# A change to a kernel

A Trainium2 kernel in Tile. Each change is traced through the code before it is run; then its result is given, and at the end why.

## The inputs

From the reference program:

~~~python
D_MODEL = 1024
BATCH = 1
SEQ = 256
DEPTH = 1
CONV_A_WIDTH = 512
CONV_A_K = 3
DN_HEADS = 8
DN_DK = 128
DN_DV = 128
DN_CONV_K = 5
CHUNK = 64
DN_QK = DN_HEADS * DN_DK
DN_VW = DN_HEADS * DN_DV
N_BRANCH = 2
D_FF = 2816
N_MOD = 9
EPS = 1e-6
SPLIT_SIZES = (
    CONV_A_WIDTH,
    CONV_A_WIDTH,
    CONV_A_WIDTH,
    2 * DN_QK + DN_VW,
    DN_VW,
    4 * DN_HEADS,
    N_BRANCH * D_MODEL,
)
IN_COLS = sum(SPLIT_SIZES)
SPLIT_OFFSETS = tuple(int(v) for v in np.cumsum(SPLIT_SIZES)[:-1])
DEPTH_2 = 2
N_MIXERS = 2
N_ATTN_LAYERS = (DEPTH_2 + 1) // 2
N_MLSTM_LAYERS = DEPTH_2 // 2
DA_HEADS = 8
DA_HEAD_DIM = 64
DA_V_DIM = 2 * DA_HEAD_DIM
DA_PROJ = 3 * DA_HEADS * 2 * DA_HEAD_DIM
Q_BLOCK = 128
REL_BUCKETS = 32
REL_MAX_DIST = 128
ML_HEADS = 4
ML_V_DIM = D_MODEL // ML_HEADS
ML_QK_DIM = ML_V_DIM // 2
ML_CHUNK = 64
CONV_WIDTH = 4
ML_QK_WIDTH = 2 * ML_HEADS * ML_QK_DIM
ML_V_WIDTH = ML_HEADS * ML_V_DIM
D_FF_2 = 4 * D_MODEL
_drawn_inputs = setup_inputs
def setup_inputs(seed=0):
    out = dict(first_inputs(seed))
    for name, value in second_inputs(seed + 1).items():
        if name != "x":
            out[name + "_2"] = value
    return out
def setup_inputs(seed=0):
    import zlib
    import numpy as np
    out = dict(_drawn_inputs(seed))
    spreads = {}
    factors = {'norm_ffn1': 4.169,
     'dn_norm': 8.0,
     'norm_ffn2': 7.014,
     'attn_lambda_q1_2': 8.0,
     'mlstm_norm_2': 2.844,
     'mlstm_b_i_2': 64.0,
     'mlstm_conv_b_2': 33.446,
     'mlstm_head_norm_2': 3.848}
    for name, (base, spread) in spreads.items():
        noise = np.random.default_rng([zlib.crc32(name.encode()), seed]).standard_normal(out[name].shape)
        drawn = base * np.exp(spread * noise) if base else spread * noise
        out[name] = __import__('jax').numpy.asarray(drawn.astype(out[name].dtype))
    for name, factor in factors.items():
        out[name] = (out[name] * factor).astype(out[name].dtype)
    return out
~~~

## The kernel

This version passes the check below. Parts that the changes do not touch are left out, as marked.

~~~python
from collections import deque
from contextlib import ExitStack
import numpy as np
import concourse.bass as bass
import concourse.tile as tile
from concourse import mybir
from concourse._compat import with_exitstack
F32 = mybir.dt.float32
F32R = mybir.dt.float32r
I32 = mybir.dt.int32
AF = mybir.ActivationFunctionType
ALU = mybir.AluOpType
AX = mybir.AxisListType
PSUM = bass.MemoryType.PSUM
P = 128
D = 1024
S = 256
KT = D // P
EPS = 1e-6
DFF = 2816
# ... lines 21 to 27 stand in the diff
NRAW1 = 5
NSLOT1 = 4
NFIRST = 7
def _plan(stages):
    plan = []
    if "ffn1" not in stages:
        for v in range(9):
            plan += [("ada", "w_ada", "ada", (v, k)) for k in range(0, KT, 2)]
    def cols(name, c0, c1):
        plan.append(("w", name, "cols", (c0, c1)))
    def rows(name, k0, tag="w"):
        plan.append((tag, name, "rows", (k0,)))
    def ada(v):
        return [("ada", "w_ada", "ada", (v, k)) for k in range(0, KT, 2)]
    def ffn(nm, extra=()):
        extra = deque(extra)
        n0 = 0
        if nm == "ffn1":
            n0 = NFIRST
            for n in range(0, NFIRST - 3, 2):
                rows(f"w_{nm}_down", n)
        for n in range(n0, NFF):
            cols(f"w_{nm}_up", n * P, DFF + n * P)
            if n % 2 == 1 and n >= 3:
                rows(f"w_{nm}_down", n - 3)
            if extra and n >= 2:
                plan.append(extra.popleft())
        rows(f"w_{nm}_down", NFF - 2)
        assert not extra
    def mlp(l):
        for n in range(0, NFF2, 2):
            cols(f"mlp_w1_2[{l}]", n * P, (n + 1) * P)
            if n >= 2:
                rows(f"mlp_w2_2[{l}]", n - 2)
        rows(f"mlp_w2_2[{l}]", NFF2 - 2)
    if "ffn1" in stages:
        sc, sh = ([("adac", "w_ada", "adac", (v, j)) for j in range(KT // 2)] for v in (1, 0))
        a, b = ([("w", "w_ffn1_up", "kmaj", (2 * j, n0, n1)) for j in range(KT // 2)] for n0, n1 in FIRST)
        plan += [sc[0], sh[0], a[0]]
        for j in range(1, KT // 2):
            plan += [sc[j], b[j - 1], sh[j], a[j]]
        plan.append(b[-1])
        ffn("ffn1", ada(2) + ada(4) + ada(3))
    if "mixer" in stages:
        z0 = 4608
        for i in range(0, NLATE, 2):
            cols("w_in", z0 + i * P, z0 + (i + 1) * P)
        pend = deque(ada(5) + ada(7) + ada(6) if "ffn1" in stages else [])
        def spare():
            if pend:
                plan.append(pend.popleft())
        for hp in range(4):
            for r in (1, 0, 2):
                c0 = 1536 + r * 1024 + hp * 256
                cols("w_in", c0, c0 + P)
        for i in range(NLATE, 8, 2):
            cols("w_in", z0 + i * P, z0 + (i + 1) * P)
            spare()
# ... lines 86 to 92 stand in the diff
            cols("w_in", c0, c0 + P)
            spare()
            if i == 6:
                for n in range(0, 8, 4):
                    plan.append(("w", "w_a_out", "k4", (n * P,)))
        for i in range(0, 8, 2):
            c0 = 5664 + i * P
            cols("w_in", c0, c0 + P)
            spare()
        for i in range(0, 8, 2):
# ... lines 103 to 109 stand in the diff
        for i in range(0, 8, 2):
            cols("attn_w_in_2", i * P, (i + 1) * P)
            cols("attn_w_in_2", D + i * P, D + (i + 1) * P)
            plan.append(("w", "attn_w_in_2", "wide", (2 * D + i * P,)))
        for i in range(0, 8, 2):
            rows("attn_w_out_2", i)
    if "mlp0" in stages:
        mlp(0)
    if "mlstm" in stages:
        for h in range(4):
            cols("mlstm_w_in_2", h * P, 512 + h * P)
            plan.append(("w", "mlstm_w_in_2", "wide", (D + 2 * h * P,)))
        for i in range(0, 8, 2):
            cols("mlstm_w_in_2", 2 * D + i * P, 2 * D + (i + 1) * P)
        for i in range(0, 8, 2):
            rows("mlstm_w_out_2", i)
    if "mlp1" in stages:
        mlp(1)
    return plan
def _chunk(w, how, at):
    if how == "cols":
        return np.concatenate(
            [w[:, c:c + P].reshape(KT, P, P).transpose(1, 0, 2).reshape(P, D) for c in at], 1)
    if how == "wide":
        return w[:, at[0]:at[0] + 2 * P].reshape(KT, P, 2 * P).transpose(1, 0, 2).reshape(P, 2 * D)
    if how == "k4":
        return w[:, at[0]:at[0] + 4 * P].reshape(4, P, 4, P).transpose(1, 2, 0, 3).reshape(P, 2 * D)
    if how == "rows":
        return w[at[0] * P:(at[0] + 2) * P].reshape(2, P, D).transpose(1, 0, 2).reshape(P, 2 * D)
    if how == "ada":
        v, k = at
        return w[k * P:(k + 2) * P, v * D:(v + 1) * D].reshape(2, P, D).transpose(1, 0, 2).reshape(P, 2 * D)
    if how == "kmaj":
        k, n0, n1 = at
        t = np.stack([w[k * P:(k + 2) * P, c + n * P:c + (n + 1) * P].reshape(2, P, P)
                      for n in range(n0, n1) for c in (0, DFF)], 2)
        t = t.transpose(1, 0, 2, 3).reshape(P, -1)
        return np.concatenate([t, np.zeros((P, 2 * D - t.shape[1]), t.dtype)], 1)
    if how == "adac":
        v, j = at
        c = v * D + j * S
        return w[:, c:c + S].reshape(KT, P, S).transpose(1, 0, 2).reshape(P, 2 * D)
    raise ValueError(how)
def _fm(v):
    v = np.asarray(v).reshape(-1)
    return np.ascontiguousarray(v.reshape(-1, P).T)
def _rep(v):
    v = np.asarray(v).reshape(1, -1)
    return np.broadcast_to(v, (P, v.shape[1]))
def _pad(v):
    v = np.asarray(v)
    out = np.zeros((P, v.shape[1]), v.dtype)
    out[:v.shape[0]] = v
    return out
def _vectors(i):
    out = {}
    out["b_ada"] = _fm(i["b_ada"])
    for n in ("norm_ffn1", "norm_mix", "norm_ffn2", "norm_final", "attn_norm_2", "mlstm_norm_2",
              "mlp_norm_2", "final_norm_2", "dn_norm", "attn_subln_2", "mlstm_conv_b_2",
              "mlstm_head_norm_2"):
        out[n] = _fm(i[n])
    for n in ("conv_a", "conv_dn", "mlstm_conv_w_2"):
        w = np.asarray(i[n])[0]
        out[n] = w.reshape(w.shape[0], -1, P).transpose(2, 1, 0).reshape(P, -1)
    out["a_log"] = np.concatenate([_rep(i["a_log_fwd"]), _rep(i["a_log_bwd"])], 1)
    out["dt_bias"] = np.concatenate([_rep(i["dt_bias_fwd"]), _rep(i["dt_bias_bwd"])], 1)
    out["lam"] = np.concatenate([_rep(i[f"attn_lambda_{n}_2"]) for n in ("q1", "q2", "k1", "k2")], 1)
    out["rel"] = _pad(np.asarray(i["rel_bias_2"]))
    out["rel"][32] = 1.0
    out["b_if"] = _pad(np.stack([np.asarray(i["mlstm_b_i_2"])[0], np.asarray(i["mlstm_b_f_2"])[0]], 1))
    return out
def _t5_bucket(dist):
    n = np.maximum(dist, 0).astype(np.int64)
    d = np.maximum(n, 1).astype(np.float32)
    large = 16 + (np.log(d / np.float32(16)) / np.float32(np.log(128 / 16)) * np.float32(16)).astype(np.int32)
    return np.where(n < 16, n, np.minimum(large, 31))
def _constants():
    f = np.float32
    out = {}
    r = np.arange(P)
# ... lines 190 to 211 left out
class Stream:
    NRAW, NSLOT, AHEAD = 3, 3, 2
# ... lines 214 to 226 left out
    def load(self, c):
        nc = self.k.nc
        while self.loaded <= min(c, len(self.plan) - 1):
            _, _, how, at = self.plan[self.loaded]
# ... lines 231 to 238 left out
    def prep(self):
# ... lines 240 to 249 left out
        if kind == "ada":
# ... lines 251 to 257 left out
            if kt == KT - 1:
                self.todo.append((self.used + 1, v, self.acc))
        else:
# ... lines 261 to 268 left out
            self.ready.append((hi, lo, (name, how, at, half)))
# ... lines 270 to 283 left out
    def reduce(self, now=False):
        while self.todo and (now or self.todo[0][0] < self.used):
            _, v, acc = self.todo.popleft()
# ... lines 287 to 290 left out
    def next(self, name, ahead=AHEAD):
        self.fill(ahead + 1)
        hi, lo, what = self.ready.popleft()
        assert what[0] == name, (what, name)
        self.used += 1
        self.reduce()
        return hi, lo
class Kern:
    def __init__(self, ctx, tc, arg, voff, coff, plan, stages):
# ... lines 300 to 307 left out
        self.st = Stream(self, plan)
# ... lines 309 to 330 left out
    def unit(self, name):
        w = self.st.next(name)
# ... lines 333 to 355 left out
    def later(self, n, fn):
        self.lag.append([n, fn])
    def flush(self, all=False):
        now, self.lag = self.lag, []
        for e in now:
            e[0] -= 1
            if e[0] > 0 and not all:
                self.lag.append(e)
            else:
                e[1]()
    def tick(self, n=1):
        for _ in range(n):
            for g in list(self.side):
                try:
                    next(g)
# ... lines 371 to 377 left out
    def rsqrt(self, out, x, n, sh=None):
# ... lines 379 to 383 left out
        for _ in range(3):
# ... lines 385 to 397 left out
    def ada_cols(self, npe, ps=None):
        nc = self.nc
        raw, (v, j) = self.st.take()
        raw = raw.rearrange("p (k c) -> p k c", k=KT)
        acc = self.first.tile([P, 2, S], F32, tag="acc", name="acc1", bufs=2)
        for k in range(npe):
            a, c = acc[:, k % 2], self.cact[:, k:k + 1]
            if k < 2:
                nc.vector.tensor_scalar(a, raw[:, k], c, None, op0=ALU.mult)
            else:
                nc.vector.scalar_tensor_tensor(a, raw[:, k], c, a, op0=ALU.mult, op1=ALU.add)
        if ps is None:
            ps = self.first_ps
        ps = ps[:, 4 * j + 2 * v:4 * j + 2 * v + 2]
        m = self.mods[:, v * KT + 2 * j:v * KT + 2 * j + 2]
        def products():
            for i in range(2):
                s = slice(i * P, (i + 1) * P)
                for k in range(npe, KT):
                    nc.tensor.matmul(ps[:, i:i + 1], lhsT=raw[:, k, s], rhs=self.cact[:, k:k + 1],
                                     start=i == 0 and k == npe, stop=False, skip_group_check=True)
        def sums():
            for i in range(2):
                for e in range(2):
                    nc.tensor.matmul(ps[:, i:i + 1], lhsT=acc[:, e, i * P:(i + 1) * P], rhs=self.ones,
                                     start=npe == KT and e == 0, stop=e == 1, skip_group_check=npe < KT)
        def out():
            nc.vector.tensor_tensor(m, ps, self.vec("b_ada", v * KT + 2 * j, 2), op=ALU.add)
        return products, sums, out
# ... lines 427 to 446 left out
    def first_products(self, done):
        name = "w_ffn1_up"
        st = self.st
        banks = [[self.acc2() for _ in range(4)], [self.up2() for _ in range(3)]]
        accs = [[b[:, i] for b in bs for i in range(2)] for bs in banks]
        def part(g, kt, mid=()):
            wh, wl = st.next(name, 0)
# ... lines 454 to 463 left out
        self.first_ada[0][2]()
        t = self.first_t(0)
        _, sums, out = self.first_ada[1]
        sums()
        st.fill(1)
        out()
        st.fill(2)
        self.first_x(t)()
        for j in range(KT // 2):
            more = j < KT // 2 - 1
            if more:
                products, sums, out = self.ada_cols(NDVE)
            st.fill(3)
            part(0, 2 * j)
            if more:
# ... lines 479 to 482 left out
                products, sums, out = self.ada_cols(NDVE)
            else:
                st.fill(5)
# ... lines 486 to 488 left out
            st.fill(2)
            part(1, 2 * j, (products, sums) if more else ())
            if more:
                st.fill(2)
                out()
                st.fill(3)
                self.first_x(t)()
            else:
                self.flush()
            part(1, 2 * j + 1)
    def mod(self, v):
        return self.mods[:, v * KT:(v + 1) * KT]
    def sq_start(self):
        self.ssum = self.work.tile([P, 2, S], F32, tag="ssum", name="ssum", bufs=1)
    def sq_add(self, j):
        nc = self.nc
        h = self.h[:, 2 * j:2 * j + 2]
        if j == 0:
            nc.scalar.activation(self.ssum, h, AF.Square)
            return
        sq = self.work.tile([P, 2, S], F32, tag="sq", name="sq", bufs=2)
        nc.scalar.activation(sq, h, AF.Square)
        nc.gpsimd.tensor_tensor(self.ssum, self.ssum, sq, op=ALU.add)
    def norm_sum(self):
        nc = self.nc
        if self.sqs is not None:
            return self.norm_sum2()
        ps = self.up()
        for b in range(2):
            for i in range(2):
                nc.tensor.matmul(ps[:, b:b + 1], lhsT=self.ssum[:, i, b * P:(b + 1) * P], rhs=self.ones,
                                 start=i == 0, stop=i == 1)
        m = self.small.tile([P, 2], F32, tag="nm", name="nm")
        nc.vector.tensor_scalar(m, ps[:, 0:2], 1.0 / D, EPS, op0=ALU.mult, op1=ALU.add)
        self.rtok = self.work.tile([P, 2], F32, tag="rtok", name="rtok")
        self.rsqrt(self.rtok, m, 2)
    def norm_sum2(self):
        nc = self.nc
        ps = self.up()
        for b in range(2):
            for k in range(KT):
                nc.tensor.matmul(ps[:, 2 * b:2 * b + 2], lhsT=self.sqs[k // 2][:, k % 2, b * P:(b + 1) * P],
                                 rhs=self.wsq[:, k], start=k == 0, stop=k == KT - 1)
        m = self.small.tile([P, 2, 2], F32, tag="nm2", name="nm2")
        r = self.work.tile([P, 2, 2], F32, tag="rtok2", name="rtok2", bufs=1)
        nc.vector.tensor_scalar(m, ps[:, 0:4].rearrange("p (b k) -> p k b", b=2), 1.0 / D, None, op0=ALU.mult)
        nc.vector.tensor_scalar(m[:, 0], m[:, 0], EPS, None, op0=ALU.add)
        nc.vector.scalar_tensor_tensor(m[:, 1], m[:, 0], EPS, m[:, 1], op0=ALU.mult, op1=ALU.add)
        self.rsqrt(r.rearrange("p a b -> p (a b)"), m.rearrange("p a b -> p (a b)"), 4)
        self.rtok1, self.rtok = r[:, 0], r[:, 1]
    def spread(self, ps, tok, c0=0):
        for b in range(2):
            self.nc.tensor.matmul(ps[:, c0 + b * P:c0 + (b + 1) * P],
                                  lhsT=tok[:, b:b + 1].to_broadcast([P, P]), rhs=self.const("ident"),
                                  start=True, stop=True)
    def norm_spread(self):
        ps = self.up()
        self.spread(ps, self.rtok)
        self.rs = self.work.tile([P, S], F32, tag="rs", name="rs", bufs=1)
        self.nc.scalar.copy(self.rs, ps)
        if self.sqs is not None:
            ps = self.up()
            self.spread(ps, self.rtok1)
            self.r1 = self.r1_tile
            self.nc.scalar.copy(self.r1, ps)
            self.sqs = None
    def new_x(self):
        self.xh = self.xpool.tile([P, KT, S], F32R, tag="xh", name="xh")
        self.xl = self.xpool.tile([P, KT, S], F32R, tag="xl", name="xl")
        return self.xh, self.xl
    def wide_x(self, es, s):
        p = self.xwp = es.enter_context(self.tc.tile_pool(name="xw", bufs=1, side="right"))
        x = [p.tile([P, KT, SX], F32R, name=n) for n in ("xwh", "xwl")]
        s = s.unsqueeze(2).to_broadcast([P, KT, 2])
        self.nc.scalar.copy(x[0][:, :, S:], s)
        self.nc.vector.tensor_sub(x[1][:, :, S:], s, x[0][:, :, S:].bitcast(F32))
        return x
    def x_late(self, j, a, x):
        nc = self.nc
        for k in (2 * j, 2 * j + 1):
            nc.scalar.mul(x[0][:, k, :S], self.h[:, k], a[:, k:k + 1])
        def low():
            for k in (2 * j, 2 * j + 1):
                nc.vector.scalar_tensor_tensor(x[1][:, k, :S], self.h[:, k], a[:, k:k + 1],
                                               x[0][:, k, :S].bitcast(F32), op0=ALU.mult, op1=ALU.subtract)
        self.later(1, low)
    def x_full(self, a, s):
        nc = self.nc
# ... lines 577 to 584 stand in the diff
                nc.vector.scalar_tensor_tensor(t[k], self.h[:, k], a[:, k:k + 1], self.rs,
                                               op0=ALU.mult, op1=ALU.mult)
            for k in ks:
                nc.scalar.activation(x[0][:, k], t[k], AF.Identity, bias=s[:, k:k + 1])
            def low(ks=ks, t=t):
                for k in ks:
                    nc.vector.scalar_tensor_tensor(x[1][:, k], t[k], s[:, k:k + 1], x[0][:, k].bitcast(F32),
                                                   op0=ALU.add, op1=ALU.subtract)
            self.later(1, low)
            yield
    def late_bias(self, ps):
        b = self.small.tile([P, 1], F32, tag="lbias", name="lbias", bufs=8)
        self.nc.vector.tensor_copy(b, ps[:, S:S + 1])
        return b
    def mod_gain(self, v, norm):
        a = self.small.tile([P, KT], F32, tag="gain", name="gain")
        self.nc.vector.scalar_tensor_tensor(a, self.mod(v), 1.0, self.vec(norm), op0=ALU.add, op1=ALU.mult)
        return a
    def late(self):
        self.held, self.groups = deque(), 0
    def group(self, fn):
        self.groups += 1
        self.held.append(fn)
        if self.groups == 1:
            self.norm_sum()
        elif self.groups == 2:
            self.norm_spread()
        if self.groups >= 2:
            while self.held:
                self.held.popleft()()
    def down_start(self):
        self.accs = [self.acc2() for _ in range(KT // 2)]
        self.acc = [self.accs[n // 2][:, n % 2] for n in range(KT)]
    def down(self, name, kts, first, last, xs, end=None):
        if not last:
            for i, (xh, xl) in enumerate(xs):
                wh, wl = self.unit(name)
                for n in range(KT):
                    s = slice(n * P, (n + 1) * P)
# ... lines 624 to 630 stand in the diff
            for i, (xh, xl) in enumerate(xs):
                self.mm3(self.acc[n], w[i][0][:, s], w[i][1][:, s], xh, xl, False, i == len(xs) - 1)
            if n % 2:
                end(n // 2)
        self.flush(True)
    def end_step(self, gate, late):
        nc = self.nc
        double = isinstance(late, tuple) and late[0] == "double"
        if double:
            _, late, x = late
            self.sqs = []
        elif late is not None:
            late, x = late
        if not double:
            self.sq_start()
        def end(j):
            ks = (2 * j, 2 * j + 1)
            if gate is None:
                nc.vector.tensor_tensor(self.h[:, 2 * j:2 * j + 2], self.accs[j], self.h[:, 2 * j:2 * j + 2],
                                        op=ALU.add)
            else:
                for k in ks:
                    nc.vector.scalar_tensor_tensor(self.h[:, k], self.acc[k], gate[:, k:k + 1], self.h[:, k],
                                                   op0=ALU.mult, op1=ALU.add)
            self.flush()
            if late is not None:
                self.x_late(j, late, x)
            if double:
                sq = self.sqp.tile([P, 2, S], F32, name="sqd")
                nc.scalar.activation(sq, self.h[:, 2 * j:2 * j + 2], AF.Square)
                self.sqs.append(sq)
            else:
                self.sq_add(j)
        return end
    def swiglu(self, nm, gate_v, late, wide=None, after_wide=None, first=None):
        nc = self.nc
        up, dn = f"w_{nm}_up", f"w_{nm}_down"
        g = {}
        with ExitStack() as es:
            fp = es.enter_context(self.tc.tile_pool(name=nm, bufs=2))
            if first is None:
                self.down_start()
            def product(n, a, b):
                gf = fp.tile([P, S], F32, tag="gf", name="gf", bufs=4)
                a(gf)
                b(gf)
                gh = fp.tile([P, S], F32R, tag="gh", name="gh", bufs=8 if first else 6)
                gl = fp.tile([P, S], F32R, tag="gl", name="gl", bufs=8 if first else 6)
                self.split(gf, gh, gl)
                g[n] = (gh, gl)
            def silu(ps):
                sa = fp.tile([P, S], F32, tag="sa", name="sa", bufs=3)
                nc.scalar.activation(sa, ps, AF.Silu)
                return sa
            def whole(n, sa, ps):
                product(n, lambda gf: None, lambda gf: nc.vector.tensor_tensor(gf, ps, sa, op=ALU.mult))
            n0 = 0
            if first is not None:
                n0 = NFIRST
                self.first_products(lambda n, a, b: whole(n, silu(a), b))
                first.close()
                self.down_start()
                for n in range(0, NFIRST - 3, 2):
                    self.down(dn, None, n == 0, False, [g.pop(n), g.pop(n + 1)])
            for n in range(n0, NFF):
                if wide is not None and 2 * n < NLATE:
                    pa = self.up(SX)
                    self.unit_cols(pa, up, wide)
                    sa = fp.tile([P, S], F32, tag="sa", name="sa", bufs=3)
                    def gate_a(pa=pa, sa=sa):
                        t = fp.tile([P, S], F32, tag="ta", name="ta", bufs=2)
                        nc.vector.tensor_tensor(t, pa[:, :S], self.rs, op=ALU.mult)
                        nc.scalar.activation(sa, t, AF.Silu, bias=self.late_bias(pa))
                    self.group(gate_a)
                    pb = self.up(SX)
                    self.unit_cols(pb, up, wide)
                    def gate_b(pb=pb, sa=sa, n=n):
                        def a(gf):
                            nc.vector.tensor_tensor(gf, pb[:, :S], self.rs, op=ALU.mult)
                        def b(gf):
                            nc.vector.scalar_tensor_tensor(gf, gf, self.late_bias(pb), sa, op0=ALU.add, op1=ALU.mult)
                        product(n, a, b)
                    if 2 * n + 2 == NLATE:
                        self.flush()
                    self.group(gate_b)
                    if 2 * n + 2 == NLATE:
# ... lines 717 to 758 left out
    def bias_job(self):
# ... lines 760 to 774 left out
        for _ in range(6):
# ... lines 776 to 793 left out
    def attn_core(self, hp, q, k, bank):
# ... lines 795 to 802 left out
        def logits(i):
            lgs = []
            for m in range(2):
# ... lines 806 to 809 left out
                lgs.append(lg)
# ... lines 811 to 878 left out
        for i in range(2):
# ... lines 880 to 884 left out
            self.ys.append((yh, yl))
    def attention(self, late):
        nc = self.nc
        x = (self.xh, self.xl)
        with ExitStack() as es:
# ... lines 890 to 896 left out
            for hp in range(4):
                qk = []
                for nm in "qk":
                    t = ap.tile([P, 2, S], F32, tag=nm, name=nm, bufs=2)
                    qk.append(t)
# ... lines 902 to 913 left out
                self.side.append(self.attn_core(hp, qk[0], qk[1], bank))
# ... lines 915 to 1049 left out
    def dn_inverse(self):
# ... lines 1051 to 1074 left out
        for _ in range(3):
# ... lines 1076 to 1090 left out
        for _ in range(3):
# ... lines 1092 to 1195 left out
    def dn_rest(self):
# ... lines 1197 to 1200 left out
        while live or h < 8:
            if h < 8 and len(live) < 4:
                live.append(self.dn_solve(h))
                h += 1
            for g in list(live):
                try:
                    next(g)
# ... lines 1208 to 1210 left out
    def mixer(self, wide, wide_es, late):
        nc = self.nc
        nm = "w_in"
        with ExitStack() as es:
# ... lines 1215 to 1223 left out
            self.side.append(self.x_full(self.gain_mix, self.mod(3)))
            for n in range(NLATE):
# ... lines 1226 to 1230 left out
                if n == NLATE - 1:
# ... lines 1232 to 1239 left out
            with self.tc.tile_pool(name="mix1", bufs=1) as m1:
# ... lines 1241 to 1267 left out
                for hp in range(4):
                    kqv = []
                    for r in (1, 0, 2):
                        t = m1.tile([P, 2, S], F32, tag=f"qkv{r}", name=f"qkv{r}", bufs=2)
                        kqv.append(t)
# ... lines 1273 to 1276 left out
                        if hp == 0 and r == 1:
# ... lines 1278 to 1281 left out
                            self.side.append(chain())
                    pairs.append(kqv)
                for n in range(NLATE, 8):
# ... lines 1285 to 1295 left out
            self.side.append(self.dn_rest())
# ... lines 1297 to 1471 left out
    def mlstm(self, late):
# ... lines 1473 to 1475 left out
        with ExitStack() as es:
# ... lines 1477 to 1514 left out
            for h in range(4):
# ... lines 1516 to 1520 left out
                if h == 0:
                    pg = self.up()
                    for k in range(KT):
                        self.mm3(pg[:64], wgh[:, k], wgl[:, k], x[0][:, k], x[1][:, k], k == 0, k == KT - 1)
                    self.group(lambda: self.side.append(self.ml_gates(pg)))
                pv = self.unit_wide(nm, x)
                def evac(pv=pv, h=h):
                    for b in range(2):
                        nc.scalar.mul(self.v[:, b, h * S:(h + 1) * S], pv[b], self.rtok[:, b:b + 1])
                self.group(evac)
                def core(h=h, qk=qk):
                    for _ in range(4 if h == 0 else 2):
                        yield
                    yield from self.ml_core(h, *qk)
                self.side.append(core())
            for n in range(8):
                ps = self.up()
                self.unit_cols(ps, nm, x)
                while n // 2 not in self.ym:
                    self.flush()
                    self.tick()
                gated(n, ps)
            nm = "mlstm_w_out_2"
            assert not self.side
            self.down_start()
            for i in range(3):
                self.down(nm, None, i == 0, False, [ys[2 * i], ys[2 * i + 1]])
            self.flush(True)
            self.down(nm, None, False, True, [ys[6], ys[7]], self.end_step(None, late()))
    def h_settle(self):
        if not self.unsettled:
            return
        self.unsettled = False
        for k in range(KT):
            self.nc.vector.scalar_tensor_tensor(self.h[:, k], self.h[:, k], self.vec("norm_final", k, 1), self.r1,
                                                op0=ALU.mult, op1=ALU.mult)
    def first_late(self, a, x):
        for j in range(KT // 2):
            self.x_late(j, a, x)
        self.flush(True)
    def run(self):
        nc, arg, st = self.nc, self.arg, self.stages
        self.xpool = self.pool("x", 1)
        self.dram = self.ctx.enter_context(self.tc.tile_pool(name="dram", bufs=1, space=bass.MemoryType.DRAM))
        self.vecs = self.keep.tile([P, arg["vecs"].shape[1]], F32, name="vecs")
        self.consts = self.keep.tile([P, arg["consts"].shape[1]], F32, name="consts")
        self.h = self.keep.tile([P, KT, S], F32, name="h")
        self.cact = self.keep.tile([P, KT], F32, name="cact")
        self.ones = self.keep.tile([P, 1], F32, name="ones")
        self.mods = self.keep.tile([P, 9 * KT], F32, name="mods")
        self.wsq = self.keep.tile([P, KT, 2], F32, name="wsq")
        self.r1_tile = self.keep.tile([P, S], F32, name="r1")
        self.unsettled = False
        self.sqs = None
        es0 = ExitStack()
        self.first = es0.enter_context(self.tc.tile_pool(name="first", bufs=1, side="right"))
        c = self.small.tile([P, KT], F32, tag="c", name="c")
        nc.sync.dma_start(c, arg["c"])
        self.st.load(2)
        nc.scalar.dma_start(self.h, arg["x"])
        nc.scalar.dma_start(self.vecs, arg["vecs"])
        nc.scalar.dma_start(self.consts[:, :P], arg["consts"][:, :P])
        nc.vector.memset(self.ones, 1.0)
        nc.scalar.activation(self.cact, c, AF.Silu)
        self.sq_start()
        if "ffn1" in st:
            sq = self.first.tile([P, 3, 2, S], F32, name="sq1")
            h = self.h.rearrange("p (j a) s -> p j a s", a=2)
            nc.scalar.activation(self.ssum, h[:, 0], AF.Square)
            nc.scalar.activation(sq[:, 0], h[:, 1], AF.Square)
            for j in (1, 2):
                nc.vector.tensor_tensor(sq[:, j], h[:, j + 1], h[:, j + 1], op=ALU.mult)
            for j in (1, 2, 0):
                nc.vector.tensor_tensor(self.ssum, self.ssum, sq[:, j], op=ALU.add)
            self.new_x()
            self.gain1 = self.first.tile([P, KT], F32, name="gain1")
            self.first_ps = self.up()
            self.first_ada = [self.ada_cols(6, self.acc2()[:, 0])]
            products, sums, _ = self.first_ada[0]
            products()
# ... lines 1601 to 1607 stand in the diff
                self.sq_add(j)
            self.st.start()
        nc.scalar.dma_start(self.consts[:, P:], arg["consts"][:, P:])
        w = self.vec("norm_final")
        nc.vector.tensor_copy(self.wsq[:, :, 0], self.ones.to_broadcast([P, KT]))
        nc.vector.tensor_tensor(self.wsq[:, :, 1], w, w, op=ALU.mult)
        if "ffn1" not in st:
            es0.close()
        wes = ExitStack()
        late = {}
        def wide(v, norm):
            def fn():
                self.gain_mix = self.keep.tile([P, KT], F32, name=f"gain{v}")
                nc.vector.scalar_tensor_tensor(self.gain_mix, self.mod(v + 1), 1.0, self.vec(norm),
                                               op0=ALU.add, op1=ALU.mult)
                self.xw = self.wide_x(wes, self.mod(v))
                return self.gain_mix, self.xw
            return fn
        def plain(g):
            def fn():
                return g, self.new_x()
            return fn
        def none():
            return None
        def double():
            self.unsettled = True
            self.sqp = self.fin.enter_context(self.tc.tile_pool(name="sqp", bufs=4, side="right"))
            a = self.keep.tile([P, KT], F32, name="gain_da")
            nc.vector.tensor_tensor(a, self.vec("norm_final"), self.vec("attn_norm_2"), op=ALU.mult)
            return "double", a, self.new_x()
        before = {"mixer": wide(3, "norm_mix"), "ffn2": wide(6, "norm_ffn2"), "attn": plain(self.vec("attn_norm_2")),
                  "mlp0": plain(self.vec("mlp_norm_2", 0, KT)), "mlstm": plain(self.vec("mlstm_norm_2")),
                  "mlp1": plain(self.vec("mlp_norm_2", KT, KT)), None: none}
        if st[0] != "ffn1":
            self.first_late(*before[st[0]]())
        self.fin = self.ctx.enter_context(ExitStack())
        for i, name in enumerate(st):
            nxt = st[i + 1] if i + 1 < len(st) else None
            late = before[nxt]
            if name == "ffn1":
                self.swiglu("ffn1", 2, late, first=es0)
            elif name == "mixer":
                self.mixer(self.xw, wes, late)
            elif name == "ffn2":
                self.late()
                self.side.append(self.x_full(self.gain_mix, self.mod(6)))
                def after_wide():
                    wes.close()
                    if nxt == "attn":
                        self.side.append(self.bias_job())
                self.swiglu("ffn2", 8, double if nxt == "attn" else late, self.xw, after_wide)
                if nxt is None:
                    self.norm_out("norm_final")
            elif name == "attn":
                if i == 0:
                    self.side.append(self.bias_job())
                    self.drain()
                self.attention(late)
            elif name == "mlstm":
                self.mlstm(late)
            else:
                self.mlp(int(name[-1]), late)
                if name == "mlp1":
                    self.norm_out("final_norm_2")
        if st[-1] not in ("ffn2", "mlp1"):
            nc.sync.dma_start(arg["out"], self.h)
    def norm_out(self, norm):
        nc = self.nc
        self.norm_sum()
        self.norm_spread()
        for j in range(KT // 2):
            for k in (2 * j, 2 * j + 1):
                nc.vector.scalar_tensor_tensor(self.h[:, k], self.h[:, k], self.vec(norm, k, 1), self.rs,
                                               op0=ALU.mult, op1=ALU.mult)
            q = nc.scalar if j % 2 else nc.sync
            q.dma_start(self.arg["out"][:, 2 * j:2 * j + 2], self.h[:, 2 * j:2 * j + 2])
@with_exitstack
def tile_kernel(ctx, tc, arg, voff, coff, plan, stages):
    with tc.manual_schedule():
        Kern(ctx, tc, arg, voff, coff, plan, stages).run()
ALL = ("ffn1", "mixer", "ffn2", "attn", "mlp0", "mlstm", "mlp1")
def _arrays(inputs, stages=ALL):
# ... lines 1690 to 1692 left out
    for c, (_, name, how, at) in enumerate(plan):
# ... lines 1694 to 1698 left out
    voff, _ = _offsets(vecs)
    coff, _ = _offsets(consts)
# ... lines 1701 to 1715 left out
def kernel(**inputs):
# ... lines 1717 to 1720 left out
    arg = {n: nc.dram_tensor(f"in_{n}", a.shape, mybir.dt.from_np(a.dtype), kind="ExternalInput").ap()
           for n, a in arrays.items()}
    arg["out"] = nc.dram_tensor("out_h", (P, KT, S), F32, kind="ExternalOutput").ap()
# ... lines 1724 to 1728 left out
~~~

## The check

Each version is built for the chip and then run in the instruction-level simulator with its race detector on. The run must end, and the outputs must be finite and agree with the reference within bounds. A version can fail by a data race, a semaphore race, a deadlock, NaN or inf, wrong values, a read of memory that it has not written, or a refusal by the build. The simulator fills memory that was never written with NaN and refuses most reads of bytes that still belong to an earlier tile. Tile gives a tile its slot at its first write; tiles of one tag take their slots in the order in which the code first writes them, while other ready work may be reordered; a deadlock over slots is found when the kernel is built.

## Change 1, to the kernel above

~~~diff
--- before.py
+++ after.py
@@ -21,7 +21,7 @@
 DFF2 = 4096
 NFF = DFF // P
 NFF2 = DFF2 // P
-NLATE = 6
+NLATE = 8
 SX = S + 2
 FIRST = ((0, 4), (4, 7))
 NDVE = 7
@@ -86,7 +86,7 @@
         ca = [r * 512 + i * P for i in range(4) for r in range(3)]
         for i in range(0, 12, 2):
             cols("w_in", ca[i], ca[i + 1])
-            if i % 4 == 0:
+            if i == 0:
                 spare()
         for i in (4, 6, 0, 2):
             c0 = 6688 + ((i + 4) % 8) * P
@@ -103,7 +103,9 @@
             cols("w_b_out", i * P, (i + 1) * P)
             if i >= 2:
                 rows("w_out", i - 2)
+            spare()
         rows("w_out", 6)
+        assert not pend
     if "ffn2" in stages:
         ffn("ffn2", ada(8) if "ffn1" in stages else ())
     if "attn" in stages:
@@ -577,8 +579,7 @@
         while self.groups < 2:
             yield
         x = self.new_x()
-        for j in range(KT // 2):
-            ks = (2 * j, 2 * j + 1)
+        for ks in ((0,), (1,), (2,), (3,), (4, 5), (6, 7)):
             t = {}
             for k in ks:
                 t[k] = self.xwp.tile([P, S], F32, tag="xt", name="xt", bufs=4)
@@ -624,7 +625,7 @@
                     self.mm3(self.acc[n], wh[:, s], wl[:, s], xh, xl,
                              first and i == 0 and n % 2 == 0, False)
             return
-        w = [self.st.next(name) for _ in xs]
+        w = [self.st.next(name, self.st.AHEAD - i) for i in range(len(xs))]
         self.flush()
         for n in range(KT):
             s = slice(n * P, (n + 1) * P)
@@ -1601,7 +1602,7 @@
             self.norm_sum()
             sums()
             self.norm_spread()
-            self.first_ada.append(self.ada_cols(4))
+            self.first_ada.append(self.ada_cols(6))
             self.first_ada[1][0]()
         else:
             for j in range(KT // 2):
~~~

### Trace

1. The diff in order.
- `NLATE` goes from 6 to 8. It sets the plan's first z columns, the wide passes in `swiglu`, and two loop ranges in `mixer`.
- In the plan, the `ca` loop calls `spare()` only at `i == 0`, the `w_b_out` loop calls `spare()` each trip, and `assert not pend` is added.
- `x_full` takes steps `(0,),(1,),(2,),(3,),(4,5),(6,7)` on tag `xt`, bufs 4.
- The last `down` fetches with `AHEAD - i`.
- The second `ada_cols` call takes 6 instead of 4 DVE terms: tag `acc` (name `acc1`), bank `first_ps`.

2. Does `assert not pend` hold? `pend` has 3 × 4 = 12 entries with `ffn1`, else none. The calls now are: `range(8, 8, 2)` gives 0, `ca` gives 1, the loop `(4, 6, 0, 2)` gives 4, the 5664 loop gives 4, and `w_b_out` gives 4. That makes 13. The old sum was 1 + 3 + 4 + 4 = 12. Twelve pops empty the deque, and the thirteenth meets `if pend:` and does nothing. The assert passes.

3. Does the plan still match the consumer? `next` asserts only the name, and `w_in` names are shared, so order matters beyond the assert. The plan now puts z columns 0 to 7 first in four chunks, then the `hp` chunks, and the later z loop is empty. The consumer runs `for n in range(NLATE)`, then the `hp` loop, then `for n in range(NLATE, 8)`, which is empty too. Both sides move by the same constant, so column pairs stay aligned. The body of lines 1226 to 1239 is left out, as is 1285 to 1295, so what else those trips advance is not shown.

4. Are modulation vectors 5, 7 and 6 complete before their readers, now that they come later? The order is `ada(5) + ada(7) + ada(6)`. Pops 1 to 4 (vector 5) end in the `(4, 6, 0, 2)` loop at `i == 0`, before any `w_out`. Pops 9 to 12 are vector 6; pop 9 is the last of the 5664 loop and pops 10 to 12 fall in `w_b_out` trips 0, 2 and 4. The tail of the plan is therefore wb 4,5; `w_out` 2,3; ada (last of vector 6); wb 6,7; `w_out` 4,5; `w_out` 6,7.

5. Call U the number of units used before wb 6. The final ada chunk has to be prepared before wb 6 enters `ready`, so at its preparation `used` is at most U. It queues `(self.used + 1, v, self.acc)`, thus at most U+1. `reduce` runs in each `next` once `todo[0][0] < self.used`, so at latest when `used` is U+2, after wb 7. The final `w_out` pass needs U+4 units consumed before it. If `mixer` evaluates its `late()` as `mlstm` does, in the arguments of the last `down`, mods 6 and 7 have their writer in program order two units earlier. `wide(6, ...)` then reads `self.mod(7)` and `self.mod(6)` after that. The mixer's own call is left out; on the printed lines this closes.

6. Do the wide trips of `swiglu` close? With `2 * n < NLATE`, n runs 0 to 3. Each trip makes two groups: group 1 calls `norm_sum`, group 2 calls `norm_spread` and empties `held`, groups 3 to 8 run at once. The end test `2 * n + 2 == NLATE` is true at n = 3, the last wide trip (formerly n = 2, 6 = 6). Since 8 is even the test is reached. Each `pa` and `pb` is `up(SX)`, 258 fp32 = 1032 bytes, within one 2 KiB bank. At most two are held ungated, at groups 1 and 2, as for any `NLATE`. `late_bias` has bufs 8 and each tile is read in the very next activation or DVE op of its gate, so more trips do not lengthen its life.

7. Is `x_full` finished in time and can its slots lock? It yields until `groups` is 2, then makes 6 steps where it made 4. Groups after the second: 6 in `ffn2` (3 to 8) where there were 4. In `mixer`, if each of 8 trips is one group, also 6 where there were 4. The step count grows with the group count. The ticks themselves and the closing block are left out.

8. Slots of `xt`: steps 0 to 3 take slots 0, 1, 2, 3; step `(4, 5)` reuses 0 and 1; step `(6, 7)` reuses 2 and 3. A slot is free once the deferred `low` of its earlier tile has been issued and run. Would two steps without a `flush` lock? The heaviest two adjacent steps are `(4,5)` and `(6,7)`, four tiles, the same four as two old pairs. Three steps without a flush would be 5 tiles at the tail (3, 4, 5, 6, 7), where the old code would hold 6. So for an equal run of unflushed steps the new grouping never needs more slots.

9. Closure binding in `low(ks=ks, t=t)`: `t = {}` is fresh each step and bound by default, and `ks` is a tuple of one or two, so each `low` reads its own tiles. Every k from 0 to 7 appears once, so `xh` and `xl` are fully written. The operands keep shape `[P, S]`.

10. Final `down`: `w = [self.st.next(name, self.st.AHEAD - i) ...]` with two `xs` gives ahead 2 then 1, so `fill(3)` then `fill(2)`. After the first pop two units remain ready, so the second call prepares nothing and pops the second. Formerly the second `fill(3)` prepared a fourth unit while both `w` pairs were unread; that pressure only falls. `AHEAD` is a class attribute, so `self.st.AHEAD` resolves. The next `next` fills again with its default, so no unit is skipped.

11. `ada_cols(6)` for the second column block: DVE runs k = 0 to 5, with k = 0 and 1 writing `acc[:, 0]` and `acc[:, 1]` before the accumulating `a` reads. `products` runs k = 6 and 7; `start` is true only at i = 0, k = 6. By the Trainium skill's PSUM page that clears the has-written bits of the whole bank; column 1 then finds its bit clear, overwrites at k = 6 and adds at k = 7. `sums` has `start` false because `npe == KT` is false, and adds two halves. Every k is summed once: 6 + 2 = 8. `products` for this block runs right after creation, and `sums` and `out` follow in `first_products` before the next `ada_cols(NDVE)` products. The `acc1` ring of 2 holds the first block, whose `sums()` already ran, and this one.

12. Space: no new tile or larger bufs appears; `xt` stays at four tiles of 1 KiB per partition.

13. Weighing: counts, plan order, modulation timing, slots and accumulation flags close on printed lines. The riskiest new access is the read of mods 6 and 7 after their later production, closed by `self.todo[0][0] < self.used` two units past the last ada chunk. What stays unshown is progress of side generators around the emptied z loop in `mixer`, where a hang over `xt` slots or a lost step could arise. The forecast is a pass.

Verdict before the run: it passes the check (chance of passing: 77 in 100).

### Result

The version passed the check.

## Why change 1 passed

A near version read memory that it had not written, or went out of bounds:

~~~text
RuntimeError: Attempt to read data for sbuf tensor mods_94 (id: 11) accessed memory that's uninitialized
~~~

From that version to this one:

~~~diff
--- before.py
+++ after.py
@@ -87,5 +87,5 @@
         for i in range(0, 12, 2):
             cols("w_in", ca[i], ca[i + 1])
-            if i % 4 == 0:
+            if i == 0:
                 spare()
         for i in (4, 6, 0, 2):
@@ -104,5 +104,7 @@
             if i >= 2:
                 rows("w_out", i - 2)
+            spare()
         rows("w_out", 6)
+        assert not pend
     if "ffn2" in stages:
         ffn("ffn2", ada(8) if "ffn1" in stages else ())
~~~

`pend` holds 3 × 4 = 12 chunks, from `ada(5) + ada(7) + ada(6)`, and one `spare()` call puts at most one of them in the plan. With `NLATE = 8` the loop `for i in range(NLATE, 8, 2)` makes no trip, so its old call is lost.

The near version kept `if i % 4 == 0:` and had no call in the `w_b_out` loop: 0 + 3 + 4 + 4 = 11 calls. The twelfth chunk, vector 6 with `k` = 6, never entered the plan. Vector 6 is queued for its sum only at `if kt == KT - 1:`, so its columns of `mods` stayed unwritten. The message names `mods_94` as uninitialized. The reader is likely `self.xw = self.wide_x(wes, self.mod(v))` with v = 6, since the message names no instruction.

This version makes 0 + 1 + 4 + 4 + 4 = 13 calls. The call after `rows("w_out", i - 2)` takes the last three chunks at `i` = 0, 2 and 4, and `assert not pend` refuses a plan that drops one. The last chunk stands before `w_b_out` columns 6 and 7, four units ahead of the final `w_out` pair.

The deciding rule, that every queued chunk must be emitted before its vector is read, comes from the code; the message shows the breach.

The trace in hindsight. The forecast was right. Step 2 decided it: 1 + 4 + 4 + 4 = 13 calls for 12 chunks, recounted and correct. It put the question only as whether the assert holds, and did not count the unrevised calls under `NLATE = 8`, which give 11. Steps 4, 5 and 13 nevertheless placed the risk on `mods` 6 and 7, the tensor of the near version's message.

Steps 3, 5 and 7 rested on left-out lines: the `mixer` trips, where its `late()` is called, and the ticks of the side generators. For this check the result settles those doubts, including the `xt` slots: no wrong column, late read or lock appeared. It says nothing of a chip.

To carry over. When a changed constant shortens a loop that also drains a queue of planned loads, recount all drain calls against the queue's length. Then check that the last item drained still comes before the read of what it completes.
